# Gated linear recurrence and pooled mixing layer with squared-ReLU feed-forward

A Trainium2 kernel in Tile, and a series of changes to it. Each change is traced through the code, then its result is given.

The kernel runs one layer on 1024 tokens of width 1024: input projections, a gated recurrence over eight heads, a pooled branch, gating, an output projection with layer norm, and a squared-ReLU feed-forward with a final norm. Most large matrix products use a seven-product scheme over 512-token halves, and each operand is split into a high and a low float32r part, so that `prod` issues three matmuls per term. `hgrn` handles one head and half at a time: VectorE scans the gates, TensorE forms the scores in `sc`, `V.copy_predicated` copies them under `cmask` into a zeroed `at`, and `o` adds the carried state. PSUM is shared as single-bank tiles under the tags "pj" (4), "tr" (2) and "hg" (2); SBUF rings such as "w", "c" and "act" feed the products, and DRAM tiles carry results between phases. Dependences between tiles generate all semaphores, while `tc.issue_after` and `tc.high_priority` only shape the issue order.

## The inputs

The reference program's inputs, by name, type and shape:

~~~text
x: float32 [1, 1024, 1024]
w_in: float32 [1, 1024, 7168]
lb_logits: float32 [2, 1024]
hgrn_norm_g: float32 [1, 1024]
w_a: float32 [1, 1024, 1024]
w_pool: float32 [1, 4, 256, 256]
pool_scale: float32 [1, 1024]
w_out: float32 [1, 1024, 1024]
ln1_g: float32 [1, 1024]
ln1_b: float32 [1, 1024]
w_up: float32 [1, 1024, 4096]
w_down: float32 [1, 4096, 1024]
ln2_g: float32 [1, 1024]
ln2_b: float32 [1, 1024]
~~~

## The kernel

This version passes the check below. Parts that the changes do not touch are left out, as marked.

~~~python
import math
from contextlib import ExitStack, contextmanager, nullcontext
import concourse.bass as bass
import concourse.tile as tile
from concourse import mybir
from concourse.masks import make_identity
from concourse._compat import with_exitstack
F32 = mybir.dt.float32
F32R = mybir.dt.float32r
U32 = mybir.dt.uint32
AF = mybir.ActivationFunctionType
ALU = mybir.AluOpType
_TC = dict(schedule_with_timeline_sim=True)
P = 128
S = 1024
D = 1024
FF = 4096
KT = D // P
HEADS = 8
HALF = 512
CH = HALF // P
SUB = 16
NB = HALF // SUB
HALO = 16
LINE = 16
NW = 10
PRIO_LAST = 3000
QUARTER = HALF // 2
PRIO = 60
IDLE_PRODUCTS = 12
WINDOWS = (2, 4, 8, 16)
ALPHA = 2.0 ** 0.25
LN_EPS = 1e-5
RMS_EPS = 1e-6
QSCALE = float(P) ** -0.5
PSUM = bass.MemoryType.PSUM
# ... lines 37 to 55 left out
):
    nc = tc.nc
    V, A, G, PE = nc.vector, nc.scalar, nc.gpsimd, nc.tensor
# ... lines 59 to 62 left out
    const = ctx.enter_context(tc.tile_pool(name="const", bufs=1))
    pp = ctx.enter_context(tc.tile_pool(name="pp", bufs=4, space=PSUM))
    hd = ctx.enter_context(tc.tile_pool(name="hd", bufs=1, space=bass.MemoryType.DRAM))
    stat = ctx.enter_context(tc.tile_pool(name="stat", bufs=1))
    pad = ctx.enter_context(tc.tile_pool(name="pad", bufs=1, side="right"))
    G.memset(pad.tile([P, 24], F32, name="pad_top"), 0.0)
    rows_scope, w_scope = ExitStack(), ExitStack()
    act = ctx.enter_context(tc.tile_pool(name="act", bufs=28))
    seq = [0]
    def nm(s):
        seq[0] += 1
        return f"{s}_{seq[0]}"
    def act_tile():
        return act.tile([P, 2, HALF], F32R, tag="act", name=nm("act"))
    def ps_tile(tag="pj", bufs=4):
        return pp.tile([P, HALF], F32, tag=tag, name=nm("ps_" + tag), bufs=bufs)
    def f(t):
        return t.bitcast(F32)
    def mm3(ps, terms):
        n = len(terms)
        for i, (wh, wl, xh, xl) in enumerate(terms):
            PE.matmul(ps, wh, xh, start=i == 0, stop=False)
            PE.matmul(ps, wh, xl, start=False, stop=False)
            PE.matmul(ps, wl, xh, start=False, stop=i == n - 1)
    def split_act(src):
        t = act_tile()
        hi, lo = t[:, 0], t[:, 1]
        A.copy(hi, src)
        V.tensor_sub(lo, src, f(hi))
        return hi, lo
    def split(src, tile_of):
        hi, lo = tile_of(), tile_of()
        A.copy(hi, src)
        V.tensor_sub(lo, src, f(hi))
        return hi, lo
    def split_into(t, src):
        hi = A.copy(t[:, 0], src)
        return V.tensor_sub(t[:, 1], src, f(t[:, 0])), hi
    ident = const.tile([P, P], F32, name="ident")
    make_identity(nc, ident)
    cmask = const.tile([P, P], F32, name="cmask")
# ... lines 104 to 108 left out
    eps_rms = const.tile([P, 1], F32, name="eps_rms")
    G.memset(eps_rms, RMS_EPS)
    eps_ln = const.tile([P, 1], F32, name="eps_ln")
    G.memset(eps_ln, LN_EPS)
    inv_n = const.tile([P, HALO], F32, name="inv_n")
# ... lines 114 to 119 left out
    def behind_parts(name):
        with tc.issue_after(made_last[name]), tc.issue_after(made_hi[name]):
            yield
    def transposed(tiles, off, kp, tag):
        ps = ps_tile(tag, 2)
        for c in range(CH):
            done = PE.transpose(ps[:, c * P : (c + 1) * P], tiles[c][:, off + kp * P : off + (kp + 1) * P], ident)
        return ps, done.ins
    def in_parts(name, kp, src):
        xp[name][kp] = act_tile()
        made_last[name], made_hi[name] = (i.ins for i in split_into(xp[name][kp], src))
    xt = [[None] * CH for _ in range(3)]
    def first_tokens(name, *tags):
        for kp in range(CH):
            ps, _ = transposed(r[:CH], HALF if name == "a12" else 0, kp, tags[kp % len(tags)])
            in_parts(name, kp, ps)
            A.copy(xt[name == "a12"][kp], ps)
    def second_tokens(name, *tags):
        a11, a12, s = xt
        turned = []
        for kp in range(CH):
            if name in ("s3", "a22"):
                ps, done = transposed(r[CH:], HALF if name == "a22" else 0, kp, tags[kp % len(tags)])
                turned.append(done)
            if name == "s3":
                V.tensor_sub(s[kp], a11[kp], ps)
            elif name == "s1":
                V.tensor_add(a11[kp], s[kp], a11[kp])
            elif name == "s4":
                V.tensor_sub(a12[kp], a12[kp], s[kp])
            in_parts(name, kp, dict(s3=s, s2=s, s1=a11, s4=a12)[name][kp] if name != "a22" else ps)
            if name == "a22":
                V.tensor_sub(s[kp], ps, s[kp])
        return turned
    def prod(ps, w, name, first):
        wh, wl = w
        for k in range(CH):
            th, tl = xp[name][k][:, 0], xp[name][k][:, 1]
            PE.matmul(ps, wh[:, k], th, start=first and k == 0, stop=False, skip_group_check=True)
            PE.matmul(ps, wh[:, k], tl, start=False, stop=False, skip_group_check=True)
            PE.matmul(ps, wl[:, k], th, start=False, stop=k == CH - 1, skip_group_check=True)
    def raw_tile():
        return wq.tile([P, CH, 2, P], F32, tag="raw", name=nm("raw"), bufs=2)
# ... lines 163 to 177 left out
    def loaded_blocks(*args):
        raw, load = w_blocks(*args)
        load(0, 1)
        return raw
    def w_tile():
        return wq.tile([P, CH, P], F32R, tag="w", name=nm("w"), bufs=NW)
    def w_part(src):
        return split(src, w_tile)
    def w_diff(a, b):
        t = wq.tile([P, CH, P], F32, tag="t", name=nm("t"), bufs=2)
        V.tensor_sub(t, a, b)
        return t
    n_c = [0]
    def c_wide(short=None):
        n_c[0] += short is None
        pool, n = (wq, 2) if (n_c[0] % 3 == 0 if short is None else short) else (ca, 4)
        return pool.tile([P, HALF + 2 * HALO], F32, tag="c", name=nm("c"), bufs=n)[:, : HALO + HALF]
    spare = []
    def c_tile(short=None):
        return spare.pop() if spare else c_wide(short)[:, HALO:]
    def c_soon():
        return c_tile(True)
    def c_late():
        return c_tile(False)
    def pair(raw, rooms, takes, pz_tag="pj", twin=False, pc_tag="pj"):
        b11, b12, b21, b22 = raw if len(raw) == 4 else (raw[kh][:, :, n] for kh in range(2) for n in range(2))
        c, ps = {}, {}
        def copied(room, ps):
            t = room()
            A.copy(t, ps)
            return t
        def added(t, ps):
            V.tensor_add(t, t, ps)
            return t
        def t3():
            c["t"] = w_diff(b22, b12)
            return w_part(c["t"])
        def t2():
            if not twin:
                V.tensor_add(c["t"], c["t"], b11)
            return w_part(c["t"])
# ... lines 219 to 225 left out
        def t1():
            return w_part(w_diff(b12, b11))
        def p1(w):
            ps["a"] = ps_tile()
            prod(ps["a"], w, "a11", True)
            c[11] = copied(rooms[0], ps["a"])
        def p2(w):
            ps["c"] = ps_tile(pc_tag, 4 if pc_tag == "pj" else 2)
            prod(ps["c"], w, "a12", True)
# ... lines 235 to 246 left out
        def p4(w):
            prod(ps["z"], w, "a22", False)
            if not twin:
                with tc.high_priority(PRIO):
                    takes[2](added(c[21], ps["z"]))
        def p5(w):
            prod(ps["a"], w, "s1", False)
            with tc.high_priority(PRIO):
                takes[3](added(c[22], ps["a"]))
        def p3(w):
            prod(ps["a"], w, "s4", False)
            with tc.high_priority(PRIO):
                takes[1](ps["a"])
        def t0():
            return w_part(b11)
        def b_21():
            return w_part(b21)
        def b_22():
            return w_part(b22)
# ... lines 266 to 274 left out
        )
    def run(*pairs, made=(), behind=()):
        for i, steps in enumerate(zip(*pairs)):
            made_now = list(made[i]) if made else []
            if made_now:
                made_now.pop(0)()
            with tc.issue_after(made_last[behind[i]]) if behind and behind[i] else nullcontext():
                ws = [{operand: operand() for operand in operands} for operands, _ in steps]
            for n in range(len(ws[0])):
                if made_now:
                    made_now.pop(0)()
                for w, (_, products) in zip(ws, steps):
                    operand, product = products[n]
                    product(w[operand])
    def run_second(pairs, third):
        def later(name, tag=None, after=None):
            def made():
                with tc.issue_after(made_last[after]) if after else nullcontext():
                    second_tokens(name, tag)
            return made
        made = (
            (lambda: None, later("a22", "tr")), (later("s2", after="s3"),), (later("s1", after="s2"),),
            (later("s4", after="s1"),), (),
        )
        behind = (None, "s3", None, None, None)
        run(*(p[2 : 3] for p in pairs), made=made, behind=behind)
        run(third[:1])
        run(*(p[3 : 5] for p in pairs), made=made[1:], behind=behind[1:])
        run(third[1:2])
        run(*(p[5 :] for p in pairs), made=made[3:], behind=behind[3:])
    def row_tile():
        return w_tile().rearrange("p k c -> p (k c)")
    def dram(name, width=HALF):
        return hd.tile([P, width], F32, tag=name, name=name)
    vd = [[dram(f"v{u}_{nh}", CH * HALF) for nh in range(2)] for u in range(2)]
    ca = ctx.enter_context(tc.tile_pool(name="ca", bufs=4, reuse_waits="tile"))
    wq = w_scope.enter_context(tc.tile_pool(name="wq", bufs=1, side="right", reuse_waits="tile"))
    with tc.tile_pool(name="xr", bufs=8, side="right", reuse_waits="tile") as xr:
        prm_r = xr.tile([32, P], F32, tag="prm", name="prm_r", bufs=1)
# ... lines 314 to 316 left out
        prm = const.tile([P, 32], F32, name="prm")
# ... lines 318 to 323 left out
        lb = const.tile([P, 8], F32, name="lb")
        one_lb = const.tile([P, 8], F32, name="one_lb")
        e01 = const.tile([P, 16], F32, name="e01")
# ... lines 327 to 334 left out
        x_rows = [xr.tile([P, CH, D], F32, name=f"x{u}", bufs=1) for u in range(2)]
        for t in range(8):
            r[t] = x_rows[t // CH][:, t % CH]
        xt[:] = (
            [xr.tile([P, HALF], F32, name=f"xt{i}", bufs=1) for i in range(CH)],
            [r[c][:, :HALF] for c in range(CH)], [r[c][:, HALF:] for c in range(CH)],
        )
        def load_x(u, w):
            rows_of = x2[u * HALF : (u + 1) * HALF, w].rearrange("(t p) c -> p t c", p=P)
            nc.sync.dma_start(out=x_rows[u][:, :, w], in_=rows_of)
        def act_rows():
            return [f(act_tile()) for _ in range(2)]
        def wide_rows():
            return [xr.tile([P, CH, HALF], F32, tag="b", name=nm("b"), bufs=1)]
        def raw_tile_rows():
            return [raw_tile().rearrange("p k n c -> p (k n c)").rearrange("p (k c) -> p k c", c=HALF) for _ in range(2)]
# ... lines 351 to 356 left out
        def rows_of_block(tiles):
            return [t[:, k] for t in tiles for k in range(CH // len(tiles))]
# ... lines 359 to 369 left out
        def parts(rows):
            return [split(row, row_tile) for row in rows]
# ... lines 372 to 392 left out
        def put(u, nh, c, t):
            nc.sync.dma_start(out=vd[u][nh].rearrange("p (c d) -> p c d", d=HALF)[:, c], in_=t)
        c11, c21, c22 = ([None] * CH for _ in range(3))
        taken = {}
        def copied(rooms, room):
            def take(c, ps):
                rooms[c] = room()
                A.copy(rooms[c], ps)
            return take
        def take_p2(c, ps):
            V.tensor_add(c11[c], c11[c], ps)
            put(0, 0, c, c11[c])
        def take_p4(c, ps):
            c21[c] = r[CH + c][:, HALF:]
            taken["a22", c] = V.tensor_add(c21[c], c22[c], ps).ins
        def take_p6(c, ps):
            made_last["p6"] = taken["s2", c] = V.tensor_add(c21[c], c21[c], ps).ins
            put(1, 0, c, c21[c])
        def take_p5(c, ps):
            V.tensor_add(c22[c], c22[c], ps)
            put(1, 1, c, c22[c])
        def take_p3(c, ps):
            t = c_soon()
            A.copy(t, ps)
            put(0, 1, c, t)
        first_tokens("a11", "tr", "tr", "hg", "hg")
        w = parts(b11)
        first_tokens("a12", "tr")
        onto_chain(w, "a11", True, copied(c11, c_late))
        with behind_parts("a11"):
            w = parts(b21)
        second_tokens("s3", "tr")
        by_rows(w, "a12", take_p2)
        with behind_parts("a12"):
            for k in range(CH):
                V.tensor_sub(b22[k], b22[k], b12[k])
# ... lines 429 to 431 left out
        by_rows(w, "s3", copied(c22, lambda: next(c22_rooms)[:, :HALF]))
        with behind_parts("s3"):
            for k in range(CH):
                V.tensor_add(b22[k], b22[k], b11[k])
# ... lines 436 to 438 left out
        by_rows(w, "a22", take_p4)
        with behind_parts("a22"):
            w = parts(b22)
        with tc.issue_after(taken["a22", 1]):
            second_tokens("s1")
        onto_chain(w, "s2", False, take_p6)
        with tc.issue_after(taken["a22", 1]):
            for k in range(CH):
                V.tensor_sub(b12[k], b12[k], b11[k])
            w = parts(b12)
        with behind_parts("s2"):
            again = wide_rows()
            load_block(again, 1, 1)
            b22 = rows_of_block(again)
        with tc.issue_after(taken["s2", 1]):
            second_tokens("s4")
        onto_chain(w, "s1", False, take_p5)
        with behind_parts("s1"):
            w = parts(b22)
        onto_chain(w, "s4", False, take_p3)
# ... lines 459 to 466 left out
    def raw_rows(src, k2, cc):
        raw = raw_tile().rearrange("p k n c -> p (k n c)").rearrange("p (k c) -> p k c", c=HALF)
        rows_of = src[k2 * P : (k2 + 2) * P, cc * HALF : (cc + 1) * HALF].rearrange("(k p) c -> p k c", p=P)
        nc.sync.dma_start(out=raw, in_=rows_of)
        return raw
    def loaded(src, tile_of):
        t = tile_of()
        nc.sync.dma_start(out=t, in_=src)
        return t
    def o_operand(name):
        where = dict(a11=lambda kp: od[kp][0], a12=lambda kp: od[kp + CH][0], a22=lambda kp: od[kp + CH][1])
        for kp in range(CH):
            src = where[name](kp) if name in where else osd[name][kp]
            xp[name][kp] = act_tile()
            split_into(xp[name][kp], loaded(src, c_tile))
    def o_sums(kp, tile_of=c_tile):
        a11, a21, a12, a22 = (loaded(od[k][u], tile_of) for k, u in ((kp, 0), (kp, 1), (kp + CH, 0), (kp + CH, 1)))
        V.tensor_add(a22, a21, a22)
# ... lines 485 to 490 left out
    hgp = hg_scope.enter_context(tc.tile_pool(name="hgp", bufs=1, reuse_waits="tile"))
    mg_scope = ExitStack()
    with tc.tile_pool(name="tmp", bufs=1, side="right", reuse_waits="tile") as tmp:
        starts = hgp.tile([P, NB // 2, SUB], F32, name="starts")
        G.memset(starts, 0.0)
        G.memset(starts[:, :, 0:1], 1.0)
        att = [hgp.tile([P, CH, P], F32, name=f"att{i}") for i in range(1)]
        for t in att:
            G.memset(t, 0.0)
        RINGS = dict(q=3, f=3, og=2, v=2, tA=2, tC=2, st=2)
        def tt(tag, dtype=F32):
            pool = tmp if tag in ("q", "f", "og", "v") else hgp
            return pool.tile([P, HALF], dtype, tag=tag, name=nm(tag), bufs=RINGS.get(tag, 1))
        def small(tag, shape, bufs=2):
            n = math.prod(shape[1:])
            t = hgp.tile([P, max(n, LINE)], F32, tag=tag, name=nm(tag), bufs=bufs)[:, :n]
            return t if len(shape) == 2 else t.rearrange("p (a b) -> p a b", b=shape[2])
        def head_inputs(h, behind=()):
            fs, qs = [None, None], [None, None]
            def room_f():
                fs[1] = tt("f")
                return fs[1]
            def take_f(u):
                def take(src):
                    t = fs[u] = fs[u] or tt("f")
                    A.activation(t, src, AF.Sigmoid)
                    A.activation(t, t, AF.Identity, bias=lb[:, h : h + 1], scale=one_lb[:, h : h + 1])
                return take
            def take_q(u):
                def take(src):
                    t = qs[u] = tt("q")
                    A.activation(t, src, AF.Sigmoid)
                    V.scalar_tensor_tensor(t, src, QSCALE, t, ALU.mult, ALU.mult)
                return take
            run(pair(
                loaded_blocks(w_in, h * P, D + h * P), (c_soon, c_late, room_f),
                (take_q(0), take_f(0), take_q(1), take_f(1)),
            ), behind=behind)
            return fs, qs
        def values(h, u):
            src = vd[u][h // CH].rearrange("p (c d) -> p c d", d=HALF)[:, :, h % CH * P : (h % CH + 1) * P]
            return loaded(src, lambda: tmp.tile([P, CH, P], F32, tag="v", name=nm("v"), bufs=RINGS["v"]))
        def output_gates(h):
            def take(dst, src=False):
                def put(t):
                    s = c_late() if src else t
                    A.activation(s, t, AF.Sigmoid)
                    nc.sync.dma_start(out=dst, in_=s)
                return put
            run(pair(
                loaded_blocks(w_in, 3 * D + h * P, 3 * D + (h + 1) * P), (c_soon, c_late, c_late),
                (take(ogd[h][0]), take(ogd[h + 1][0], True), take(ogd[h][1]), take(ogd[h + 1][1])),
            ))
        def gates(j):
            spare = j == KT - 1
            rooms = [lambda tag=tag: tt(tag) for tag in ("q", "f", "og")] if spare else (c_soon, c_late, c_late)
# ... lines 547 to 555 left out
            more = pbd[j] if spare else (None, None)
            run(pair(
                loaded_blocks(w_in, 5 * D + j * P, 6 * D + j * P), rooms,
                (take(gad[j][0]), take(gbd[j][0], True, more[0]), take(gad[j][1]), take(gbd[j][1], False, more[1])),
            ))
        def pool_products(g):
            tags = iter(("q", "f", "og", "v") * 3)
            def room(dtype=F32):
                return tt(next(tags), dtype)
# ... lines 565 to 567 left out
            for u in range(2):
                pl = [split(loaded(pod[2 * g + i][u], room), row_tile) for i in range(2)]
                for i in range(2):
                    w = slice(i * P, (i + 1) * P)
                    j = 2 * g + i
                    t = room() if j == KT - 1 else loaded(gbd[j][u], room)
                    ps = ps_tile()
                    mm3(ps, [(wh[:, c, w], wl[:, c, w], *pl[c]) for c in range(2)])
                    if j == KT - 1:
# ... lines 577 to 580 left out
        def pooled(g):
# ... lines 582 to 597 left out
            def put(c, i, u):
                nc.sync.dma_start(out=pod[j + i][u], in_=c[:, HALO:])
            wide = [[None, None], [None, None]]
            before = small("bef", [P, HALO])
            def room(i, u):
                wide[i][u] = c_wide(False)
                return wide[i][u][:, HALO:]
            def first(c, i):
                G.memset(c[:, :HALO], 0.0)
                mean(c, 0)
                put(c, i, 0)
            def second(c, i):
                mean(c, 1)
                put(c, i, 1)
            def take_11(_):
                c = wide[0][0]
                A.copy(before, c[:, HALF:])
                first(c, 0)
            def take_21(_):
                c = wide[0][1]
                A.copy(c[:, :HALO], before)
                second(c, 0)
            def take_12(ps):
                c, c22 = c_wide(True), wide[1][1]
                A.copy(c[:, HALO:], ps)
                A.copy(c22[:, :HALO], c[:, HALF:])
                first(c, 1)
                second(c22, 1)
            run(pair(
                loaded_blocks(w_in, 4 * D + j * P, 4 * D + (j + 1) * P),
                (lambda: room(0, 0), lambda: room(0, 1), lambda: room(1, 1)), (take_11, take_12, take_21, lambda _: None),
            ))
        def blk(t):
            return t.rearrange("p (b s) -> p b s", s=SUB)
        def pairs_of(t):
            return t.rearrange("p (b e s) -> p b e s", e=2, s=SUB)
        def half64(t, e):
            return t.rearrange("p (c e b s) -> p c e b s", e=2, b=2, s=2 * SUB)[:, :, e]
        def bc(a, shape):
            return a.unsqueeze(len(a.shape)).to_broadcast(shape)
        def hgrn(h, u, ft, q, v, og, state):
            fd = tt("tA")
            for i in range(2):
                w = slice(i * QUARTER, (i + 1) * QUARTER)
                V.tensor_tensor_scan(fd[:, w], starts.rearrange("p b s -> p (b s)"), ft[:, w], 1.0, ALU.max, ALU.mult)
            k = ft
            A.activation(k, ft, AF.Identity, bias=cmask[:, P - 1 : P], scale=-1.0)
            r = tt("tC")
            for i in range(CH):
                w = slice(i * P, (i + 1) * P)
                V.reciprocal(r[:, w], fd[:, w])
            T = small("T", [P, NB])
            G.tensor_copy(T, blk(fd)[:, :, SUB - 1])
            T2 = T.rearrange("p (b e) -> p b e", e=2)
            p32 = small("p32", [P, CH, 4])
# ... lines 653 to 663 left out
            G.tensor_mul(eq[:, :, 3], p64[:, :, 0], p32[:, :, 2])
            ek = small("ek", [P, CH, 4])
            G.memset(ek[:, :, 3:4], 1.0)
            G.tensor_copy(ek[:, :, 2], p32[:, :, 3])
            G.tensor_copy(ek[:, :, 1], p64[:, :, 1])
            G.tensor_mul(ek[:, :, 0], p64[:, :, 1], p32[:, :, 1])
            V.tensor_mul(q, q, fd)
            kc = tt("tD")
            V.tensor_mul(kc, k, r)
            kr = tt("tE")
            V.tensor_mul(blk(kr), blk(kc), bc(T, [P, NB, SUB]))
            A.copy(pairs_of(kc)[:, :, 0], pairs_of(kr)[:, :, 0])
            qc = tt("tF")
            A.copy(pairs_of(qc)[:, :, 1], pairs_of(q)[:, :, 1])
            V.tensor_mul(
                pairs_of(qc)[:, :, 0], pairs_of(q)[:, :, 0],
                bc(pairs_of(r)[:, :, 0, SUB - 1], [P, NB // 2, SUB]),
            )
            V.tensor_mul(pairs_of(q)[:, :, 1], pairs_of(q)[:, :, 1], bc(T2[:, :, 0], [P, NB // 2, SUB]))
            V.tensor_mul(pairs_of(kr)[:, :, 0], pairs_of(kr)[:, :, 0], bc(T2[:, :, 1], [P, NB // 2, SUB]))
            q64 = hgp.tile([P, CH, 2, 32], F32, tag="q64", name=nm("q64"))
            k64 = hgp.tile([P, CH, 2, 32], F32, tag="k64", name=nm("k64"))
            A.copy(q64[:, :, 0], half64(q, 1)[:, :, 0])
            V.tensor_mul(q64[:, :, 1], half64(q, 1)[:, :, 1], bc(p32[:, :, 2], [P, CH, 32]))
            A.copy(k64[:, :, 1], half64(kr, 0)[:, :, 1])
            V.tensor_mul(k64[:, :, 0], half64(kr, 0)[:, :, 0], bc(p32[:, :, 1], [P, CH, 32]))
            qi = tt("tA")
            b32 = lambda t: t.rearrange("p (b s) -> p b s", s=32)
            V.tensor_mul(b32(qi), b32(q), bc(eq.rearrange("p c b -> p (c b)"), [P, 16, 32]))
            ke = tt("tC")
            V.tensor_mul(b32(ke), b32(kr), bc(ek.rearrange("p c b -> p (c b)"), [P, 16, 32]))
            pt = ps_tile("tr", 2)
            for c in range(CH):
                PE.transpose(pt[:, c * P : (c + 1) * P], ke[:, c * P : (c + 1) * P], ident)
            ket = tt("tH")
            A.copy(ket, pt)
            ds = ps_tile("hg", 2)
            for c in range(CH):
                PE.matmul(ds[:, c * P : (c + 1) * P], ket[:, c * P : (c + 1) * P], v[:, c], start=True, stop=True)
            st = tt("st")
            for c in range(CH):
                o = st[:, c * P : (c + 1) * P]
                if state is None and c == 0:
                    V.tensor_copy(o, ds[:, 0:P])
                else:
                    prev = state[:, 3 * P :] if c == 0 else st[:, (c - 1) * P : c * P]
                    V.scalar_tensor_tensor(o, prev, dec[:, c : c + 1], ds[:, c * P : (c + 1) * P], ALU.mult, ALU.add)
            sc = ps_tile("hg", 2)
            for c in range(CH):
                w = slice(c * P, (c + 1) * P)
                PE.matmul(sc[:, w], kc[:, w], qc[:, w], start=True, stop=True)
            for c in range(CH):
                PE.matmul(
                    sc[0:64, c * P + 64 : (c + 1) * P],
                    k64[:, c].rearrange("p a b -> p (a b)"),
                    q64[:, c].rearrange("p a b -> p (a b)"),
                    start=True, stop=True,
                )
            for c in range(CH):
                for b in (0, 2):
                    lo = c * P + b * 32
                    PE.matmul(
                        sc[b * 32 : b * 32 + 32, lo + 32 : lo + 64],
                        kr[:, lo : lo + 32], q[:, lo + 32 : lo + 64], start=True, stop=True,
                    )
            at = att[(2 * h + u) % 1]
            V.copy_predicated(
                at, cmask.bitcast(U32).unsqueeze(1).to_broadcast([P, CH, P]),
                sc.rearrange("p (c t) -> p c t", t=P),
            )
            o = ps_tile("hg", 2)
            for c in range(CH):
                w = slice(c * P, (c + 1) * P)
                first = state is None and c == 0
                PE.matmul(o[:, w], at[:, c], v[:, c], start=True, stop=first)
                if not first:
                    prev = state[:, 3 * P :] if c == 0 else st[:, (c - 1) * P : c * P]
                    PE.matmul(o[:, w], qi[:, w], prev, start=False, stop=True)
            ss = small("ss", [P, CH])
            on = tt("tH")
            for c in range(CH):
                w = slice(c * P, (c + 1) * P)
                A.activation(on[:, w], o[:, w], AF.Square, accum_out=ss[:, c : c + 1])
            A.activation(ss, ss, AF.Sqrt, bias=eps_rms, scale=1.0 / P)
            V.reciprocal(ss, ss)
            for c in range(CH):
                w = slice(c * P, (c + 1) * P)
                A.activation(on[:, w], o[:, w], AF.Copy, scale=ss[:, c : c + 1])
            pt = ps_tile("tr", 2)
            for c in range(CH):
                PE.transpose(pt[:, c * P : (c + 1) * P], on[:, c * P : (c + 1) * P], ident)
            V.scalar_tensor_tensor(og, pt, g_col[:, h : h + 1], og, ALU.mult, ALU.mult)
            nc.sync.dma_start(out=od[h][u], in_=og)
            return st
        EXTRAS = {(h, 1): (("pooled", h),) for h in range(4)}
        EXTRAS[4, 1] = (("gates", 0),)
        EXTRAS[5, 1] = ("gates", 1), ("o_sums", 0)
        EXTRAS[6, 1] = ("gates", 2), ("o_sums", 1)
        EXTRAS[7, 0] = ("gates", 3), ("o_sums", 2)
        EXTRAS[7, 1] = (
            ("gates", 4), ("gates", 5), ("pool_products", 0), ("pool_products", 1), ("gates", 6),
            ("pool_products", 2), ("pool_products", 3), ("gates", 7),
        )
        nxt = head_inputs(0, (None, None, "p6", None, None))
        output_gates(0)
        for h in range(HEADS):
            fs, qs = nxt
            state = None
            for u in range(2):
                v, og = values(h, u), loaded(ogd[h][u], lambda: tt("og"))
                with tc.high_priority(PRIO_LAST) if (h, u) == (HEADS - 1, 1) else nullcontext():
                    state = hgrn(h, u, fs[u], qs[u], v, og, state)
                    if (h, u) == (HEADS - 1, 1):
                        tags = iter(("tD", "tE", "tF", "tC"))
                        o_sums(h - CH, lambda: tt(next(tags)))
                if h + 1 < HEADS and u:
                    nxt = head_inputs(h + 1)
                    if h % 2:
                        output_gates(h + 1)
                for what, j in EXTRAS.get((h, u), ()):
                    dict(gates=gates, pooled=pooled, pool_products=pool_products, o_sums=o_sums)[what](j)
        hg_scope.close()
        mg = mg_scope.enter_context(tc.tile_pool(name="mg", bufs=1, reuse_waits="tile"))
        def mg_tile(tag, bufs):
            return lambda: (pk[0] if tag == "ga" else mg).tile([P, HALF], F32, tag=tag, name=nm(tag), bufs=bufs)
        pk, parked, wo = [], {}, []
        def out_row(raw, tile_of):
            hi, lo = tile_of()
            A.copy(hi, raw)
            V.tensor_sub(lo, raw, f(hi))
            wo.append((hi, lo))
        def parts_of(tile_of):
            def two():
                t = tile_of()
                return t[:, 0], t[:, 1]
            return two
# ... lines 800 to 809 left out
        def mg_raw():
            return mg.tile([P, CH, 2, P], F32, tag="raw", name=nm("raw"), bufs=3)
        def a_pair(p):
            raw = loaded_blocks(w_a, 2 * p * P, (2 * p + 1) * P, raw_tile if p % 2 else mg_raw)
            room = mg_tile("room", 4)
            takes = [gated(2 * p + i, u, p < 2) for u in range(2) for i in range(2)]
            return pair(raw, (c_tile, room, room), takes, "hg", True)
        def unpark(*which):
            for u, j in which:
                merged[u][j] = split_act(parked[u, j])
        def out_rows_of(*ks):
            for k in ks:
                out_row(loaded(w_out[k * P : (k + 1) * P, :HALF], mg_tile("gb", 2)), parts_of(act_tile))
        names = ("a11", "a12", "s3", "a22", "s2", "s1", "s4", None)
        two = [a_pair(p) for p in range(2)]
        def step(i):
            if names[i + 1]:
                o_operand(names[i + 1])
            run(*(p[i : i + 1] for p in two))
        o_operand("a11")
        for i in range(2):
            step(i)
    with tc.tile_pool(name="pk", bufs=1, side="right", reuse_waits="tile") as parking:
        pk.append(parking)
        for i in range(2, 7):
            step(i)
# ... lines 836 to 840 left out
        for i, after in enumerate(then):
            run(*(p[i : i + 1] for p in two))
            after()
        unpark((1, 0), (1, 1), (1, 2), (1, 3))
    mg_scope.close()
    rows = rows_scope.enter_context(tc.tile_pool(name="rows", bufs=8, reuse_waits="tile"))
    def stats(t, cc, st):
        V.bn_stats(st[:, cc], t[:, cc * HALF : (cc + 1) * HALF])
    def layer_norm(t, st, gamma, beta, fast=0):
        mv = stat.tile([P, 4], F32, tag="lmv", name=nm("lmv"), bufs=4)
# ... lines 851 to 853 left out
        if fast:
            parts = [slice(i, i + D // fast) for i in range(0, D, D // fast)]
            for w in parts:
                V.scalar_tensor_tensor(t[:, w], t[:, w], mean, gamma[:, w], ALU.subtract, ALU.mult)
# ... lines 858 to 866 left out
    def stat_tile():
        return stat.tile([P, 2, 6], F32, tag="lst", name=nm("lst"), bufs=8)
    def ln_params(tile_of, *srcs):
        out = []
        for src in srcs:
            out.append(tile_of())
            nc.scalar.dma_start(out=out[-1], in_=src.to_broadcast([P, D]))
        return out
    NP = FF // P // 2
    hid = [[hd.tile([P, HALF], F32, tag=f"h{i}_{s}", name=f"h{i}_{s}") for s in range(7)] for i in range(NP)]
    xd = [hd.tile([P, D], F32, tag=f"x{t}", name=f"x{t}") for t in range(8)]
    xt[0] = [c_tile() for _ in range(CH)]
    with tc.tile_pool(name="wo", bufs=1, side="right", reuse_waits="tile") as mp:
        st1 = [None] * 8
        g1, b1 = ln_params(lambda: f(act_tile()).rearrange("p a b -> p (a b)"), ln1_g, ln1_b)
        for k2 in range(0, KT, 2):
            raw = raw_rows(w_out, k2, 1)
            for k in range(2):
                n = len(wo)
                out_row(raw[:, k], (
                    (lambda: (row_tile(), row_tile())) if n < 10 else
                    parts_of(act_tile if n < 12 else lambda: mp.tile([P, 2, HALF], F32R, tag="wo", name=nm("wo"), bufs=4))
                ))
        def mix(t, cc):
            u, c = divmod(t, CH)
            if cc == 0:
                r[t] = rows.tile([P, D], F32, tag="rows", name=nm("r"))
                st1[t] = stat_tile()
                nc.sync.dma_start(out=r[t], in_=x2[t * P : (t + 1) * P, :])
            ps = ps_tile()
            w = slice(c * P, (c + 1) * P)
            mm3(ps, [(merged[u][k][0][:, w], merged[u][k][1][:, w], *wo[cc * KT + k]) for k in (0, 1, 2, 3, 4, 6, 5, 7)])
            rc = r[t][:, cc * HALF : (cc + 1) * HALF]
            V.scalar_tensor_tensor(rc, rc, ALPHA, ps, ALU.mult, ALU.add)
            stats(r[t], cc, st1[t])
            if cc == 1:
                layer_norm(r[t], st1[t], g1, b1, 2 if t >= 6 else 0)
                for i in range(2 if t == 7 else 1):
                    w = slice(i * HALF, (i + 1) * HALF) if t == 7 else slice(0, D)
                    nc.sync.dma_start(out=xd[t][:, w], in_=r[t][:, w])
        for cc in range(2):
# ... lines 908 to 915 left out
    M = 4
    def down_rows(b, out):
        rows_of = w_down[b * M * 2 * P : (b + 1) * M * 2 * P, :].rearrange("(n s p) c -> s p n c", s=2, p=P)
        def load(s, n, behind):
            with tc.issue_after(behind.ins):
                nc.sync.dma_start(out=out[s][:, n : n + 2], in_=rows_of[s][:, n : n + 2])
        return [lambda behind, s=s, n=n: load(s, n, behind) for s in range(2) for n in range(0, M, 2)]
    with tc.tile_pool(name="up", bufs=1, side="right", reuse_waits="tile") as up:
        n_c[0] = 0
        def c_wide(short=None):
            n_c[0] += 1
            pool, n = ((ca, 4), (up, 4), (ca, 4), (up, 4), (wq, 2))[n_c[0] % 5]
            return pool.tile([P, HALF + 2 * HALO], F32, tag="c", name=nm("c"), bufs=n)[:, : HALO + HALF]
        def up_raw_tile():
            return up.tile([P, CH, 2, P], F32, tag="raw", name=nm("raw"), bufs=2)
        def relu2(t, src):
            A.activation(t, src, AF.Relu)
            A.activation(t, t, AF.Square)
            return t
        def units(i, raw):
            h = [None] * 4
            def put(slot, t):
                nc.sync.dma_start(out=hid[i][slot], in_=t)
            def take(n):
                def take(src):
                    h[n] = relu2(c_tile() if n == 1 else src, src)
                return take
            def last(src):
                take(1)(src)
                h11, h12, h21, h22 = h
                s1 = c_tile()
                V.tensor_add(s1, h21, h22)
                put(4, s1)
                put(3, h22)
                V.tensor_sub(h21, h11, h21)
                put(5, h21)
                put(0, h11)
                s2 = c_tile()
                V.tensor_sub(s2, s1, h11)
                put(2, s2)
                s4 = c_tile()
                V.tensor_sub(s4, h12, s2)
                put(1, h12)
                put(6, s4)
            return pair(raw, (c_tile,) * 3, (take(0), last, take(2), take(3)), "hg", i < 2, "tr" if i == 2 else "pj")
        def up_blocks(i):
            return w_blocks(w_up, i * 2 * P, i * 2 * P + P, up_raw_tile if i % 2 else raw_tile)
        blocks = [up_blocks(i) for i in range(2)]
        for _, load in blocks:
            load(0, 1)
        pairs = [units(i, raw) for i, (raw, _) in enumerate(blocks)]
        run(pairs[0][1:2])
        run(pairs[0][:1])
        turned = second_tokens("s3", "tr", "hg")
        raw = [r[CH + n][:, :HALF].rearrange("p (k c) -> p k c", c=P) for n in range(4)]
        for kh, n in ((0, 0), (1, 0), (1, 1), (0, 1)):
            rows_of = w_up[kh * HALF : (kh + 1) * HALF, (4 + n) * P : (5 + n) * P].rearrange("(k p) c -> p k c", p=P)
            nc.sync.dma_start(out=raw[2 * kh + n], in_=rows_of)
        third = units(2, raw)
        with tc.issue_after(turned[1]):
            run(pairs[1][:1])
        with tc.issue_after(turned[3]):
            run(pairs[1][1:2])
        run_second(pairs, third)
        spare[:] = [*xt[2], *(r[t][:, HALF:] for t in range(CH, 8))]
        run(third[2:])
        spare.clear()
        rows_scope.close()
        fw = ctx.enter_context(tc.tile_pool(name="fw", bufs=1, reuse_waits="tile"))
        ws0 = [fw.tile([P, M, D], F32, tag="draw", name=nm("draw"), bufs=2) for _ in range(2)]
        for i in range(3, NP):
            raw, load = up_blocks(i)
            w_load = load(0, 1)
            if i == NP - 2:
                for part in down_rows(0, ws0):
                    part(w_load)
            run(units(i, raw))
        def high_low(tile_of):
            return tile_of(), tile_of()
# ... lines 995 to 999 left out
        def turn(ring):
            ring.append(ring.pop(0))
            return ring[-1]
        def add_to(t, n, ps):
# ... lines 1004 to 1009 left out
        def quarters(ws, g):
            return [ws[s][:, g * 2 : g * 2 + 2, n * HALF : (n + 1) * HALF] for s in range(2) for n in range(2)]
        def parts(hi, lo, src):
            A.copy(hi, src)
            V.tensor_sub(lo, src, f(hi))
            return hi, lo
        steps = (
            ("p1", 0, 1, True, (0, 0)), ("p7", 5, 0, True, (1, 1)), ("p6", 2, 1, False, (1, 0)),
            ("p4", 3, 0, False, (1, 0)), ("p5", 4, 1, False, (1, 1)), ("p3", 6, 1, False, (0, 1)),
            ("p2", 1, 0, True, (0, 0)),
        )
        NBLK = NP // M
        banks = [[ps_tile() for _ in range(CH)], [ps_tile(tag, 2) for tag in ("hg", "hg", "tr", "tr")]]
        ws = ws0
        def down_operands(b, name, slot):
            ops = []
            for g in range(2):
# ... lines 1027 to 1038 left out
                src = dict(p1=b11, p2=b21, p7=t2[g], p6=t2[g], p4=t2[g], p5=t1, p3=b22)[name]
                ops.append((*parts(hh, hl, h), *parts(wh, wl, src)))
            return ops
        def down_tile(ops, chain, fresh, c):
            ps = banks[1 - chain][c]
            w = slice(c * P, (c + 1) * P)
            for n in range(M):
                hh, hl, wh, wl = (t[:, n % 2] for t in ops[n // 2])
                PE.matmul(ps, hh[:, w], wh, start=fresh and n == 0, stop=False, skip_group_check=True)
                PE.matmul(ps, hh[:, w], wl, start=False, stop=False, skip_group_check=True)
                PE.matmul(ps, hl[:, w], wh, start=False, stop=n == M - 1, skip_group_check=True)
            return ps
        def load_y(u):
            for t in range(u * CH, u * CH + CH):
                r[t] = (
                    f(act_tile()).rearrange("p a b -> p (a b)") if t < 7 else dr.tile([P, D], F32, tag="y7", name="y7")
                )
                nc.gpsimd.dma_start(out=r[t], in_=xd[t])
# ... lines 1057 to 1063 left out
    def last_norm(t):
        mv = stat.tile([P, 4], F32, tag="lmv", name=nm("lmv"), bufs=4)
# ... lines 1066 to 1068 left out
        else:
            junk = dr.tile([P, D], F32, tag="junk", name=nm("junk"))
# ... lines 1071 to 1084 left out
    dr = ctx.enter_context(tc.tile_pool(name="dr", bufs=1, side="right", reuse_waits="tile"))
    hf.append(dr.tile([P, 2, HALF], F32, tag="hf", name=nm("hf")))
    load_y(1)
    for b in range(NBLK):
# ... lines 1089 to 1091 left out
        if last:
            for ring in (dh, dw):
                t = fw.tile([P, M, 2, HALF], F32R, tag="draw", name=nm("dx"), bufs=2)
                ring[:0] = [(t[:, n], t[:, n + 1]) for n in (0, 2)]
        for i, (name, slot, chain, fresh, (u, nh)) in enumerate(steps):
            if b == 0 and i == 0:
                continue
            if i == 2 and not last:
                ws_nxt = [(fw if b % 2 else dr).tile([P, M, D], F32, tag="draw", name=nm("draw"), bufs=2) for _ in range(2)]
# ... lines 1101 to 1103 left out
            if i == 2 and last:
                g2, b2 = ln_params(lambda: dr.tile([P, D], F32, tag="ln", name=nm("ln"), bufs=2), ln2_g, ln2_b)
# ... lines 1106 to 1126 left out
_INS = [
# ... lines 1128 to 1130 left out
_OUTS = [((1, 1024, 1024), "float32")]
def kernel(**inputs):
# ... lines 1133 to 1139 left out
    for name in _INS:
        a = _np.ascontiguousarray(inputs[name])
        arrays[f"in_{name}_dram"] = a
        args.append(nc.dram_tensor(f"in_{name}_dram", a.shape, _mybir.dt.from_np(a.dtype), kind="ExternalInput").ap())
    for i, (shape, dtype) in enumerate(_OUTS):
        dt = _mybir.dt.from_np(_np.dtype(dtype))
        args.append(nc.dram_tensor(f"out_{i}_dram", shape, dt, kind="ExternalOutput").ap())
# ... lines 1147 to 1152 left out
~~~

## The check

Each version is built for the chip and then run in the instruction-level simulator with its race detector on. The run must end, and the outputs must be finite and agree with the reference within bounds. A version can fail by a data race (a PSUM bank conflict among them), a semaphore race, a deadlock, NaN or inf, wrong values, a read of memory that it has not written, or a refusal by the build. The simulator fills memory that was never written with NaN and refuses most reads of bytes that still belong to an earlier tile. Tile gives a tile its slot at its first write; tiles of one tag take their slots in the order in which the code first writes them, while other ready work may be reordered; a deadlock over slots is found when the kernel is built.

## Change 1, to the kernel above

~~~diff
--- before.py
+++ after.py
@@ -709,9 +709,16 @@
                     prev = state[:, 3 * P :] if c == 0 else st[:, (c - 1) * P : c * P]
                     V.scalar_tensor_tensor(o, prev, dec[:, c : c + 1], ds[:, c * P : (c + 1) * P], ALU.mult, ALU.add)
             sc = ps_tile("hg", 2)
-            for c in range(CH):
-                w = slice(c * P, (c + 1) * P)
-                PE.matmul(sc[:, w], kc[:, w], qc[:, w], start=True, stop=True)
+            def score(part, lo, keys, queries):
+                PE.matmul(sc[part : part + 32, lo : lo + queries.shape[-1]], keys, queries, start=True, stop=True)
+            for c in range(CH):
+                for b in range(4):
+                    lo = c * P + b * 32
+                    score(b * 32, lo, kc[:, lo : lo + 32], qc[:, lo : lo + 32])
+            for c in range(CH):
+                for b in (0, 2):
+                    lo = c * P + b * 32
+                    score(b * 32, lo + 32, kr[:, lo : lo + 32], q[:, lo + 32 : lo + 64])
             for c in range(CH):
                 PE.matmul(
                     sc[0:64, c * P + 64 : (c + 1) * P],
~~~

The single 128-wide score matmul over `kc` and `qc` becomes 32-by-32 diagonal blocks, and a loop of `kr`/`q` blocks is added ahead of the existing one. Two things are to be checked: whether every element of `sc` that `V.copy_predicated` reads is written within that tile, and whether the `kr`/`q` blocks, now issued on both sides of the `k64` matmuls, leave the right values in `sc`.

Each 128-by-128 chunk of `sc` holds sixteen 32-by-32 blocks. The `kc`/`qc` calls write the four diagonal ones. The `kr`/`q` calls write rows 0 to 31 at columns 32 to 63 and rows 64 to 95 at columns 96 to 127. The `k64` matmul writes rows 0 to 63 at columns 64 to 127. That makes ten. Rows 32 to 63 lack columns 0 to 31, rows 64 to 95 lack 0 to 63, and rows 96 to 127 lack 0 to 95.

`V.copy_predicated` takes `sc.rearrange("p (c t) -> p c t", t=P)` as data, all 128 by 512 elements; the mask limits the store, not that operand. The "hg" slots served earlier tiles, such as the transposes of `first_tokens("a11", "tr", "tr", "hg", "hg")`. So 24 of 64 blocks still belong to an earlier tile, and the read is refused.

The repeated `kr`/`q` blocks are disjoint from the `k64` region and overwrite with equal values, so they are harmless. The six missing blocks pair keys with earlier queries; on a chip a causal mask would keep their stale bytes out of `at`.

Verdict: it reads memory that it has not written, or goes out of bounds.

Result: the version read memory that it had not written, or went out of bounds.

~~~text
RuntimeError: Attempt to read data for psum tensor ps_hg_207_1380 (id: 42) accessed memory that's potentially conflicting with
  - ps_hg_96_625 (line 78, id: 33)
~~~

## Change 2, to the kernel above

~~~diff
--- before.py
+++ after.py
@@ -74,7 +74,11 @@
         return f"{s}_{seq[0]}"
     def act_tile():
         return act.tile([P, 2, HALF], F32R, tag="act", name=nm("act"))
+    hg_tags = ["hg", "sc"]
     def ps_tile(tag="pj", bufs=4):
+        if tag == "hg":
+            hg_tags.append(hg_tags.pop(0))
+            tag, bufs = hg_tags[-1], 1
         return pp.tile([P, HALF], F32, tag=tag, name=nm("ps_" + tag), bufs=bufs)
     def f(t):
         return t.bitcast(F32)
@@ -497,6 +501,9 @@
         att = [hgp.tile([P, CH, P], F32, name=f"att{i}") for i in range(1)]
         for t in att:
             G.memset(t, 0.0)
+        hg_tags.remove("sc")
+        sc = pp.tile([P, HALF], F32, tag="sc", name="sc", bufs=1)
+        V.memset(sc, 0.0)
         RINGS = dict(q=3, f=3, og=2, v=2, tA=2, tC=2, st=2)
         def tt(tag, dtype=F32):
             pool = tmp if tag in ("q", "f", "og", "v") else hgp
@@ -675,10 +682,6 @@
             A.copy(pairs_of(kc)[:, :, 0], pairs_of(kr)[:, :, 0])
             qc = tt("tF")
             A.copy(pairs_of(qc)[:, :, 1], pairs_of(q)[:, :, 1])
-            V.tensor_mul(
-                pairs_of(qc)[:, :, 0], pairs_of(q)[:, :, 0],
-                bc(pairs_of(r)[:, :, 0, SUB - 1], [P, NB // 2, SUB]),
-            )
             V.tensor_mul(pairs_of(q)[:, :, 1], pairs_of(q)[:, :, 1], bc(T2[:, :, 0], [P, NB // 2, SUB]))
             V.tensor_mul(pairs_of(kr)[:, :, 0], pairs_of(kr)[:, :, 0], bc(T2[:, :, 1], [P, NB // 2, SUB]))
             q64 = hgp.tile([P, CH, 2, 32], F32, tag="q64", name=nm("q64"))
@@ -687,45 +690,47 @@
             V.tensor_mul(q64[:, :, 1], half64(q, 1)[:, :, 1], bc(p32[:, :, 2], [P, CH, 32]))
             A.copy(k64[:, :, 1], half64(kr, 0)[:, :, 1])
             V.tensor_mul(k64[:, :, 0], half64(kr, 0)[:, :, 0], bc(p32[:, :, 1], [P, CH, 32]))
+            V.tensor_mul(
+                pairs_of(qc)[:, :, 0], pairs_of(q)[:, :, 0],
+                bc(pairs_of(r)[:, :, 0, SUB - 1], [P, NB // 2, SUB]),
+            )
             qi = tt("tA")
             b32 = lambda t: t.rearrange("p (b s) -> p b s", s=32)
             V.tensor_mul(b32(qi), b32(q), bc(eq.rearrange("p c b -> p (c b)"), [P, 16, 32]))
             ke = tt("tC")
-            V.tensor_mul(b32(ke), b32(kr), bc(ek.rearrange("p c b -> p (c b)"), [P, 16, 32]))
+            n_ke = 4 * (CH - u)
+            V.tensor_mul(
+                b32(ke)[:, :n_ke], b32(kr)[:, :n_ke], bc(ek.rearrange("p c b -> p (c b)")[:, :n_ke], [P, n_ke, 32])
+            )
             pt = ps_tile("tr", 2)
-            for c in range(CH):
+            for c in range(CH - u):
                 PE.transpose(pt[:, c * P : (c + 1) * P], ke[:, c * P : (c + 1) * P], ident)
             ket = tt("tH")
-            A.copy(ket, pt)
+            A.copy(ket[:, : (CH - u) * P], pt[:, : (CH - u) * P])
             ds = ps_tile("hg", 2)
-            for c in range(CH):
+            for c in range(CH - u):
                 PE.matmul(ds[:, c * P : (c + 1) * P], ket[:, c * P : (c + 1) * P], v[:, c], start=True, stop=True)
             st = tt("st")
-            for c in range(CH):
+            for c in range(CH - u):
                 o = st[:, c * P : (c + 1) * P]
                 if state is None and c == 0:
                     V.tensor_copy(o, ds[:, 0:P])
                 else:
                     prev = state[:, 3 * P :] if c == 0 else st[:, (c - 1) * P : c * P]
                     V.scalar_tensor_tensor(o, prev, dec[:, c : c + 1], ds[:, c * P : (c + 1) * P], ALU.mult, ALU.add)
-            sc = ps_tile("hg", 2)
-            for c in range(CH):
-                w = slice(c * P, (c + 1) * P)
-                PE.matmul(sc[:, w], kc[:, w], qc[:, w], start=True, stop=True)
-            for c in range(CH):
-                PE.matmul(
-                    sc[0:64, c * P + 64 : (c + 1) * P],
-                    k64[:, c].rearrange("p a b -> p (a b)"),
-                    q64[:, c].rearrange("p a b -> p (a b)"),
-                    start=True, stop=True,
-                )
+            def score(part, lo, keys, queries):
+                PE.matmul(sc[part : part + 32, lo : lo + queries.shape[-1]], keys, queries, start=True, stop=True)
             for c in range(CH):
                 for b in (0, 2):
                     lo = c * P + b * 32
-                    PE.matmul(
-                        sc[b * 32 : b * 32 + 32, lo + 32 : lo + 64],
-                        kr[:, lo : lo + 32], q[:, lo + 32 : lo + 64], start=True, stop=True,
-                    )
+                    score(b * 32, lo + 32, kr[:, lo : lo + 32], q[:, lo + 32 : lo + 64])
+            for c in range(CH):
+                for b in range(2):
+                    score(b * 32, c * P + 64, k64[:, c, b], q64[:, c].rearrange("p a b -> p (a b)"))
+            for c in range(CH):
+                for b in range(4):
+                    lo = c * P + b * 32
+                    score(b * 32, lo, kc[:, lo : lo + 32], qc[:, lo : lo + 32])
             at = att[(2 * h + u) % 1]
             V.copy_predicated(
                 at, cmask.bitcast(U32).unsqueeze(1).to_broadcast([P, CH, P]),
@@ -759,10 +764,9 @@
         EXTRAS[4, 1] = (("gates", 0),)
         EXTRAS[5, 1] = ("gates", 1), ("o_sums", 0)
         EXTRAS[6, 1] = ("gates", 2), ("o_sums", 1)
-        EXTRAS[7, 0] = ("gates", 3), ("o_sums", 2)
+        EXTRAS[7, 0] = (("gates", 3),)
         EXTRAS[7, 1] = (
-            ("gates", 4), ("gates", 5), ("pool_products", 0), ("pool_products", 1), ("gates", 6),
-            ("pool_products", 2), ("pool_products", 3), ("gates", 7),
+            ("gates", 4), ("o_sums", 2), ("pool_products", 0), ("gates", 5), ("pool_products", 1), ("gates", 6), ("pool_products", 2), ("pool_products", 3), ("gates", 7),
         )
         nxt = head_inputs(0, (None, None, "p6", None, None))
         output_gates(0)
@@ -783,6 +787,7 @@
                 for what, j in EXTRAS.get((h, u), ()):
                     dict(gates=gates, pooled=pooled, pool_products=pool_products, o_sums=o_sums)[what](j)
         hg_scope.close()
+        hg_tags.append("sc")
         mg = mg_scope.enter_context(tc.tile_pool(name="mg", bufs=1, reuse_waits="tile"))
         def mg_tile(tag, bufs):
             return lambda: (pk[0] if tag == "ga" else mg).tile([P, HALF], F32, tag=tag, name=nm(tag), bufs=bufs)
~~~

Scores go into one persistent, once-zeroed `sc` through 32-row matmuls, other "hg" tiles rotate over single-slot tags, the second half skips its last state chunk, and `EXTRAS` is reordered. Two things are to be checked: whether `ps_tile` finds a free slot for every live "hg" tile before, during and after `sc` lives, and whether `V.copy_predicated` reads only zeroed or freshly written parts of `sc`.

Four "pj", two "tr", one "hg" and one "sc" tile make eight banks. Before `hg_tags.remove("sc")`, consecutive requests alternate tags, so the two of `first_tokens("a11", "tr", "tr", "hg", "hg")` lie apart. While `sc` lives, `hgrn` asks "hg" only for `ds` and `o`. The `st` chain frees `ds` without needing `o`, and the activations free `o` without needing the next `ds`, so one slot serves. After `hg_tags.append("sc")`, the two interleaved `a_pair` tiles, the two "hg" transposes of `second_tokens("s3", "tr", "hg")` and the two "hg" entries of `banks` each span both tags.

`V.memset(sc, 0.0)` writes all 128 by 512 elements. Per chunk, each call then rewrites ten 32-by-32 blocks: four from `kc`, two from `kr`, four from `k64`. These are all the blocks on or above the diagonal. The Trainium skill's PSUM page says `first_mm` clears bits, not data, so the six below stay zero. `V.copy_predicated` reads only zeros or this call's scores. With u = 1, chunk 3 of `st` is unwritten, and `state = None` drops it unread. The moved `qc` product still reads `r` and the even blocks of `q` unchanged. In `EXTRAS`, each `pool_products(g)` still follows its `gates` calls, and `o_sums(2)` follows heads 2 and 6.

Verdict: it passes the check.

Result: the version passed the check.

## Change 3, on top of change 2

~~~diff
--- before.py
+++ after.py
@@ -723,14 +723,10 @@
             for c in range(CH):
                 for b in (0, 2):
                     lo = c * P + b * 32
-                    score(b * 32, lo + 32, kr[:, lo : lo + 32], q[:, lo + 32 : lo + 64])
-            for c in range(CH):
-                for b in range(2):
-                    score(b * 32, c * P + 64, k64[:, c, b], q64[:, c].rearrange("p a b -> p (a b)"))
-            for c in range(CH):
-                for b in range(4):
-                    lo = c * P + b * 32
-                    score(b * 32, lo, kc[:, lo : lo + 32], qc[:, lo : lo + 32])
+                    PE.matmul(
+                        sc[b * 32 : b * 32 + 32, lo + 32 : lo + 64],
+                        kr[:, lo : lo + 32], q[:, lo + 32 : lo + 64], start=True, stop=True,
+                    )
             at = att[(2 * h + u) % 1]
             V.copy_predicated(
                 at, cmask.bitcast(U32).unsqueeze(1).to_broadcast([P, CH, P]),
~~~

The score section keeps only the `kr`/`q` blocks, written as a direct `PE.matmul`, and drops the loops over `k64`/`q64` and `kc`/`qc`. Two things are to be checked: whether every part of `sc` that `cmask` selects still receives its scores for each head and half, and whether the remaining matmul writes the same rows and columns of `sc` as the `score` call it replaces.

`V.memset(sc, 0.0)` runs once, before the head loop, and `sc` then persists through all sixteen `hgrn` calls. In the version it starts from, each call writes ten 32-by-32 blocks per chunk: four diagonal ones from `kc`/`qc`, four from `k64`/`q64`, two from `kr`/`q`. Now only the last two are written: rows 0 to 31 at columns 32 to 63, and rows 64 to 95 at columns 96 to 127. `k` is formed with `bias=cmask[:, P - 1 : P]` as the one of one minus f, so `cmask` selects column 127 in all 128 rows. Of that column only rows 64 to 95 receive scores; the other 96 are copied to `at` as zeros.

For the second place, the old call had `part` equal to `b * 32`, start column `lo + 32` and 32 queries. The direct matmul writes `sc[b * 32 : b * 32 + 32, lo + 32 : lo + 64]`, the same rows and columns from the same operands. That block is right.

Nothing unwritten is read, because the memset covers the tile. But `o` loses eight of ten score blocks in every chunk, diagonal ones included, so the outputs are finite and wrong.

Verdict: it gives wrong values.

Result: the version gave wrong values.

~~~text
output 0 (1, 1024, 1024): relative error 8.480e-01 (under 2e-2 is asked for); farthest at (0, 278, 221): 0.7671701908111572 for -4.007663249969482
~~~

## Change 4, to the kernel above

~~~diff
--- before.py
+++ after.py
@@ -966,6 +966,7 @@
         pairs = [units(i, raw) for i, (raw, _) in enumerate(blocks)]
         run(pairs[0][1:2])
         run(pairs[0][:1])
+        run(pairs[1][:1])
         turned = second_tokens("s3", "tr", "hg")
         raw = [r[CH + n][:, :HALF].rearrange("p (k c) -> p k c", c=P) for n in range(4)]
         for kh, n in ((0, 0), (1, 0), (1, 1), (0, 1)):
@@ -973,8 +974,6 @@
             nc.sync.dma_start(out=raw[2 * kh + n], in_=rows_of)
         third = units(2, raw)
         with tc.issue_after(turned[1]):
-            run(pairs[1][:1])
-        with tc.issue_after(turned[3]):
             run(pairs[1][1:2])
         run_second(pairs, third)
         spare[:] = [*xt[2], *(r[t][:, HALF:] for t in range(CH, 8))]
~~~

The first step of `pairs[1]` moves ahead of `second_tokens("s3", "tr", "hg")` without an ordering edge, and its second step now follows `turned[1]` instead of `turned[3]`. Two things are to be checked: whether the new first-write order on the "pj", "w" and "c" rings lets every slot be released in time, and whether the moved products still read the intended `xp` operands and `raw` weights.

`second_tokens("s3", "tr", "hg")` requests PSUM tiles under "tr" and "hg" and, through `in_parts`, `act_tile()`. The `w_up` loads behind it fill views of `r[CH + n]`, and `units(2, raw)` builds step functions. The moved step therefore passes over no request for a "pj", "w" or "c" tile. On those rings the sequence is still `pairs[0]` step 1, `pairs[0]` step 0, `pairs[1]` step 0, `pairs[1]` step 1. The two pairs need an "a" and a "c" accumulator each, four tiles for four "pj" slots. `tc.issue_after` adds only issue order; `turned[1]` is a transpose of `r[CH:]` that reads nothing from `pairs[1]`, so the earlier edge closes no circle.

The first two steps use `xp["a11"]` and `xp["a12"]`, the first two entries of `names`; `pairs[0]` already runs both before `second_tokens`. That call rebinds only `xp["s3"]`, so the moved products read the same operands. The weights of `pairs[1]` come from `blocks[1]`, loaded by `load(0, 1)` into `up_raw_tile` storage before any step. The later loads go to `r[CH + n][:, :HALF]`, which is separate storage, so every product keeps its weights.

Verdict: it passes the check.

Result: the version passed the check.

## Change 5, to the kernel above

~~~diff
--- before.py
+++ after.py
@@ -74,7 +74,11 @@
         return f"{s}_{seq[0]}"
     def act_tile():
         return act.tile([P, 2, HALF], F32R, tag="act", name=nm("act"))
+    hg_tags = ["hg", "sc"]
     def ps_tile(tag="pj", bufs=4):
+        if tag == "hg":
+            hg_tags.append(hg_tags.pop(0))
+            tag, bufs = hg_tags[-1], 1
         return pp.tile([P, HALF], F32, tag=tag, name=nm("ps_" + tag), bufs=bufs)
     def f(t):
         return t.bitcast(F32)
@@ -709,9 +713,16 @@
                     prev = state[:, 3 * P :] if c == 0 else st[:, (c - 1) * P : c * P]
                     V.scalar_tensor_tensor(o, prev, dec[:, c : c + 1], ds[:, c * P : (c + 1) * P], ALU.mult, ALU.add)
             sc = ps_tile("hg", 2)
+            def score(part, lo, keys, queries):
+                PE.matmul(sc[part : part + 32, lo : lo + queries.shape[-1]], keys, queries, start=True, stop=True)
             for c in range(CH):
-                w = slice(c * P, (c + 1) * P)
-                PE.matmul(sc[:, w], kc[:, w], qc[:, w], start=True, stop=True)
+                for b in range(4):
+                    lo = c * P + b * 32
+                    score(b * 32, lo, kc[:, lo : lo + 32], qc[:, lo : lo + 32])
+            for c in range(CH):
+                for b in (0, 2):
+                    lo = c * P + b * 32
+                    score(b * 32, lo + 32, kr[:, lo : lo + 32], q[:, lo + 32 : lo + 64])
             for c in range(CH):
                 PE.matmul(
                     sc[0:64, c * P + 64 : (c + 1) * P],
@@ -719,13 +730,6 @@
                     q64[:, c].rearrange("p a b -> p (a b)"),
                     start=True, stop=True,
                 )
-            for c in range(CH):
-                for b in (0, 2):
-                    lo = c * P + b * 32
-                    PE.matmul(
-                        sc[b * 32 : b * 32 + 32, lo + 32 : lo + 64],
-                        kr[:, lo : lo + 32], q[:, lo + 32 : lo + 64], start=True, stop=True,
-                    )
             at = att[(2 * h + u) % 1]
             V.copy_predicated(
                 at, cmask.bitcast(U32).unsqueeze(1).to_broadcast([P, CH, P]),
~~~

"hg" tiles now alternate between two single-slot tags, the `kc`/`qc` scores become 32-by-32 diagonal blocks, and the `kr`/`q` blocks move ahead of the `k64` matmuls. Two things are to be checked: whether alternating `hg_tags` gives each live "hg" tile a slot that is released in time, and whether every element of `sc` that `V.copy_predicated` reads has been written in that tile.

`hg_tags` starts with "hg" and "sc", and each "hg" request moves the front entry to the end and takes it with one slot. The banks are 4 + 2 + 1 + 1 = 8. `hgrn` requests `ds`, `sc`, `o`, so each tile waits for the one two requests back: `o` for `ds`, the next `ds` for `sc`, the next `sc` for `o`. The readers that free them are the `st` chain, `V.copy_predicated` and the activations, and none needs the waiting tile. Slots are released in time here.

Per 128-column chunk, `kc`/`qc` write four diagonal 32-by-32 blocks, `kr`/`q` two, and `k64` the four of rows 0 to 63 at columns 64 to 127. Six of sixteen, all below the diagonal, are never written. `V.copy_predicated` takes the whole of `sc` as data. Blocks kp 2 and 3 of `first_tokens("a11", "tr", "tr", "hg", "hg")` gave each tag a full-width tile earlier, so under either tag the unwritten blocks hold an earlier tile's bytes, and the read is refused. On a chip a causal `cmask` would leave those blocks unselected, so `at` would be unharmed.

Verdict: it reads memory that it has not written, or goes out of bounds.

Result: the version read memory that it had not written, or went out of bounds.

~~~text
RuntimeError: Attempt to read data for psum tensor ps_hg_207_1380 (id: 42) accessed memory that's potentially conflicting with
  - ps_hg_96_625 (line 82, id: 33)
~~~

## Change 6, to the kernel above

~~~diff
--- before.py
+++ after.py
@@ -759,10 +759,9 @@
         EXTRAS[4, 1] = (("gates", 0),)
         EXTRAS[5, 1] = ("gates", 1), ("o_sums", 0)
         EXTRAS[6, 1] = ("gates", 2), ("o_sums", 1)
-        EXTRAS[7, 0] = ("gates", 3), ("o_sums", 2)
+        EXTRAS[7, 0] = (("gates", 3),)
         EXTRAS[7, 1] = (
-            ("gates", 4), ("gates", 5), ("pool_products", 0), ("pool_products", 1), ("gates", 6),
-            ("pool_products", 2), ("pool_products", 3), ("gates", 7),
+            ("gates", 4), ("o_sums", 2), ("pool_products", 0), ("gates", 5), ("pool_products", 1), ("gates", 6), ("pool_products", 2), ("pool_products", 3), ("gates", 7),
         )
         nxt = head_inputs(0, (None, None, "p6", None, None))
         output_gates(0)
~~~

`o_sums(2)` moves from the last head's first half to its second, and the `gates` and `pool_products` entries there are interleaved differently. Two things are to be checked: whether each `pool_products(g)` still follows the `gates` calls that write the `gbd` entries it loads, and whether the new first-write order on the "c", "q", "f", "og" and "v" rings leaves no tile waiting on a later one.

`pool_products(g)` loads `gbd[j][u]` for j of 2g and 2g + 1, except j = 7. `gates(0)` to `gates(3)` belong to earlier entries. In the new list `gates(4)` and `gates(5)` precede `pool_products(2)`, and `gates(6)` precedes `pool_products(3)`. `gates(7)`, which takes `pbd[j]`, still comes last. Every load follows its writer. `o_sums(2)` loads `od[2]` and `od[6]`, which heads 2 and 6 stored before head 7 began, so its later position finds them complete.

On "q", "f", "og" and "v", only `pool_products` and `gates(7)` draw among these entries; their order 0, 1, 2, 3, then `gates(7)` is unchanged. On "c", only `o_sums(2)` and `gates(4)` swap. `gates` passes a `short` flag, so `n_c` counts as before and the four tiles of `o_sums(2)` keep their pools: at most two in `wq` with 2 slots, at most three in `ca` with 4. The loop drops what each call returns, and results pass on through DRAM tiles such as `gad` and `gbd`. On "w" and "pj", whole calls trade places, and each call reads its tiles itself. A waiting tile thus waits only for earlier calls or for earlier tiles of its own call, whose order is unchanged, and no circle forms.

Verdict: it passes the check.

Result: the version passed the check.
